# Conv-branch SiLU gate in `mix` rebuilt from Exp, add and reciprocal with its tiles spread over several steps, and the wait for the V output stores moved from `project` to `mix`

A Trainium2 kernel in raw Bass, reviewed for correctness before it was run.

## The reference

~~~python
import jax, jax.numpy as jnp
from jax import lax
import numpy as np
D_MODEL = 1024
BATCH = 1
SEQ = 512
DEPTH = 1
DEC_BATCH = 8
DEC_SEQ = 4
PAST_LEN = 256
PAGE_SIZE = 128
HEAD_DIM = 64
N_HEADS = 12
ATTN_WIDTH = N_HEADS * HEAD_DIM
CONV_CH = D_MODEL - ATTN_WIDTH
CONV_GROUPS = CONV_CH // HEAD_DIM
CONV_WIDTH = 31
IN_COLS = 3 * ATTN_WIDTH + 2 * CONV_CH
DILATIONS = ((128, 1), (512, 4), (2048, 16))
MAX_WINDOW = 2048
BAND_BLOCK = 128
ROPE_THETA = 10000.0
ATTN_SCALE = HEAD_DIM ** -0.5
NEG_INF = -1e30
N_KEYS = 128
N_EXPERTS = N_KEYS * N_KEYS
PEER_HEADS = 8
PEER_TOPK = 16
D_QUERY = 256
HALF_Q = D_QUERY // 2
PEER_CHUNK = 256
RMS_EPS = 1e-6
LN_EPS = 1e-5
kernel_name = 'hymba_conformer_dilated_peer_step'
def rms_norm(x, g):
    xf = x.astype(jnp.float32)
    y = xf * lax.rsqrt(jnp.mean(xf * xf, axis=-1, keepdims=True) + RMS_EPS)
    return (y * g.astype(jnp.float32)).astype(x.dtype)
def rope(x, pos):
    half = HEAD_DIM // 2
    inv = jnp.power(ROPE_THETA, -jnp.arange(half, dtype=jnp.float32) * (2.0 / HEAD_DIM))
    ang = pos.astype(jnp.float32)[:, None] * inv[None, :]
    cos = jnp.cos(ang)[None, :, None, :]
    sin = jnp.sin(ang)[None, :, None, :]
    xf = x.astype(jnp.float32)
    x1, x2 = xf[..., :half], xf[..., half:]
    return jnp.concatenate([x1 * cos - x2 * sin, x2 * cos + x1 * sin], axis=-1).astype(x.dtype)
def in_projection(h, w_in):
    p = h @ w_in
    lead = p.shape[:-1]
    q = p[..., :ATTN_WIDTH].reshape(lead + (N_HEADS, HEAD_DIM))
    k = p[..., ATTN_WIDTH:2 * ATTN_WIDTH].reshape(lead + (N_HEADS, HEAD_DIM))
    v = p[..., 2 * ATTN_WIDTH:3 * ATTN_WIDTH].reshape(lead + (N_HEADS, HEAD_DIM))
    u = p[..., 3 * ATTN_WIDTH:]
    g = u[..., :CONV_CH] * jax.nn.sigmoid(u[..., CONV_CH:])
    return q, k, v, g
def banded_branch(q, k, v, dil, reach):
    b, s, h, dh = q.shape
    L = s // dil
    n = b * dil
    Q = BAND_BLOCK
    nb = -(-L // Q)
    lp = nb * Q
    def to_sub(t):
        return t.reshape(b, L, dil, h, dh).transpose(0, 2, 1, 3, 4).reshape(n, L, h, dh)
    qs = jnp.pad(to_sub(q), ((0, 0), (0, lp - L), (0, 0), (0, 0))).reshape(n, nb, Q, h, dh)
    def key_blocks(t):
        t = jnp.pad(to_sub(t), ((0, 0), (Q, lp - L), (0, 0), (0, 0))).reshape(n, nb + 1, Q, h, dh)
        return jnp.concatenate([t[:, :-1], t[:, 1:]], axis=2)
    kb = key_blocks(k)
    vb = key_blocks(v)
    qi = jnp.arange(Q)[:, None]
    ki = jnp.arange(2 * Q)[None, :]
    dist = qi + Q - ki
    blk = jnp.arange(nb)[:, None, None]
    valid = (dist >= 0) & (dist <= reach) & (blk * Q - Q + ki >= 0)
    sc = jnp.einsum('nbqhd,nbkhd->nbhqk', qs, kb, preferred_element_type=jnp.float32) * ATTN_SCALE
    sc = jnp.where(valid[None, :, None], sc, NEG_INF)
    m = sc.max(axis=-1)
    p = jnp.exp(sc - m[..., None])
    l = p.sum(axis=-1)
    o = jnp.einsum('nbhqk,nbkhd->nbqhd', p, vb.astype(jnp.float32))
    def from_sub(t):
        t = t.reshape((n, lp) + t.shape[3:])[:, :L]
        t = jnp.swapaxes(t.reshape((b, dil, L) + t.shape[2:]), 1, 2)
        return t.reshape((b, s) + t.shape[3:])
    return from_sub(o), from_sub(jnp.swapaxes(m, 2, 3)), from_sub(jnp.swapaxes(l, 2, 3))
def gathered_branch(q, k_all, v_all, offset, dil, reach):
    t = q.shape[1]
    idx = offset + jnp.arange(t)[:, None] - dil * jnp.arange(reach + 1)[None, :]
    valid = idx >= 0
    idx = jnp.maximum(idx, 0)
    kg = k_all[:, idx]
    vg = v_all[:, idx]
    sc = jnp.einsum('bthd,btrhd->bthr', q, kg, preferred_element_type=jnp.float32) * ATTN_SCALE
    sc = jnp.where(valid[None, :, None, :], sc, NEG_INF)
    m = sc.max(axis=-1)
    p = jnp.exp(sc - m[..., None])
    l = p.sum(axis=-1)
    o = jnp.einsum('bthr,btrhd->bthd', p, vg.astype(jnp.float32))
    return o, m, l
def merge_branches(parts):
    m_all = jnp.stack([pm for _, pm, _ in parts])
    l_all = jnp.stack([pl for _, _, pl in parts])
    o_all = jnp.stack([po for po, _, _ in parts])
    w = jnp.exp(m_all - m_all.max(axis=0))
    den = (w * l_all).sum(axis=0)
    out = (w[..., None] * o_all).sum(axis=0) / den[..., None]
    return out.reshape(out.shape[:2] + (ATTN_WIDTH,))
def conformer_conv(g_hist, conv_w, conv_b, ln_g, ln_b):
    y = lax.conv_general_dilated(g_hist, conv_w[:, None, :].astype(g_hist.dtype), (1,), 'VALID',
                                 dimension_numbers=('NWC', 'WIO', 'NWC'),
                                 feature_group_count=CONV_CH)
    yf = (y + conv_b).astype(jnp.float32)
    mu = jnp.mean(yf, axis=-1, keepdims=True)
    var = jnp.mean(jnp.square(yf - mu), axis=-1, keepdims=True)
    yn = (yf - mu) * lax.rsqrt(var + LN_EPS) * ln_g.astype(jnp.float32) + ln_b.astype(jnp.float32)
    return (yn * jax.nn.sigmoid(yn)).astype(g_hist.dtype)
def peer(x, w_query, keys1, keys2, exp_u, exp_v):
    T, D = x.shape
    nc = -(-T // PEER_CHUNK)
    xs = jnp.pad(x, ((0, nc * PEER_CHUNK - T), (0, 0))).reshape(nc, PEER_CHUNK, D)
    k1 = keys1.astype(jnp.float32)
    k2 = keys2.astype(jnp.float32)
    def chunk_fn(xc):
        q = (xc @ w_query).astype(jnp.float32).reshape(PEER_CHUNK, PEER_HEADS, D_QUERY)
        s1 = jnp.einsum('chk,nk->chn', q[..., :HALF_Q], k1)
        s2 = jnp.einsum('chk,nk->chn', q[..., HALF_Q:], k2)
        v1, i1 = lax.top_k(s1, PEER_TOPK)
        v2, i2 = lax.top_k(s2, PEER_TOPK)
        cand = (v1[..., :, None] + v2[..., None, :]).reshape(PEER_CHUNK, PEER_HEADS, PEER_TOPK * PEER_TOPK)
        sc, ci = lax.top_k(cand, PEER_TOPK)
        e1 = jnp.take_along_axis(i1, ci // PEER_TOPK, axis=-1)
        e2 = jnp.take_along_axis(i2, ci % PEER_TOPK, axis=-1)
        eid = e1 * N_KEYS + e2
        gate = jax.nn.softmax(sc, axis=-1)
        act = jax.nn.gelu(jnp.einsum('chkd,cd->chk', exp_u[eid], xc, preferred_element_type=jnp.float32))
        out = jnp.einsum('chk,chkd->cd', gate * act, exp_v[eid].astype(jnp.float32))
        return out.astype(xc.dtype)
    return lax.map(chunk_fn, xs).reshape(nc * PEER_CHUNK, D)[:T]
def channel_block(x, g, w_query, keys1, keys2, exp_u, exp_v):
    h = rms_norm(x, g)
    y = peer(h.reshape(-1, D_MODEL), w_query, keys1, keys2, exp_u, exp_v)
    return x + y.reshape(x.shape)
def setup_inputs(seed: int = 0) -> dict:
    key = jax.random.key(seed)
    ks = jax.random.split(key, 20)
    w_buf = min(MAX_WINDOW, PAST_LEN)
    def nrm(k, shape, s):
        return s * jax.random.normal(k, shape, jnp.float32)
    return {
        'x_prompt': nrm(ks[0], (BATCH, SEQ, D_MODEL), 1.0),
        'x_sample': nrm(ks[1], (DEC_BATCH, DEC_SEQ, D_MODEL), 1.0),
        'cache_k': nrm(ks[2], (DEPTH, DEC_BATCH, w_buf, N_HEADS, HEAD_DIM), 1.0),
        'cache_v': nrm(ks[3], (DEPTH, DEC_BATCH, w_buf, N_HEADS, HEAD_DIM), 1.0),
        'state_conv': nrm(ks[4], (DEPTH, DEC_BATCH, CONV_WIDTH - 1, CONV_CH), 0.5),
        'norm1_g': 1.0 + nrm(ks[5], (DEPTH, D_MODEL), 0.01),
        'w_in': nrm(ks[6], (DEPTH, D_MODEL, IN_COLS), D_MODEL ** -0.5),
        'conv_w': nrm(ks[7], (DEPTH, CONV_WIDTH, CONV_CH), CONV_WIDTH ** -0.5),
        'conv_b': nrm(ks[8], (DEPTH, CONV_CH), 0.01),
        'conv_ln_g': 1.0 + nrm(ks[9], (DEPTH, CONV_CH), 0.01),
        'conv_ln_b': nrm(ks[10], (DEPTH, CONV_CH), 0.01),
        'w_out': nrm(ks[11], (DEPTH, D_MODEL, D_MODEL), D_MODEL ** -0.5),
        'norm2_g': 1.0 + nrm(ks[12], (DEPTH, D_MODEL), 0.01),
        'w_query': nrm(ks[13], (DEPTH, D_MODEL, PEER_HEADS * D_QUERY), D_MODEL ** -0.5),
        'sub_keys1': nrm(ks[14], (DEPTH, N_KEYS, HALF_Q), HALF_Q ** -0.5),
        'sub_keys2': nrm(ks[15], (DEPTH, N_KEYS, HALF_Q), HALF_Q ** -0.5),
        'expert_u': nrm(ks[16], (DEPTH, N_EXPERTS, D_MODEL), D_MODEL ** -0.5),
        'expert_v': nrm(ks[17], (DEPTH, N_EXPERTS, D_MODEL), 0.5),
        'final_g': 1.0 + nrm(ks[18], (D_MODEL,), 0.01),
    }
def reference(x_prompt, x_sample, cache_k, cache_v, state_conv, norm1_g, w_in, conv_w, conv_b,
              conv_ln_g, conv_ln_b, w_out, norm2_g, w_query, sub_keys1, sub_keys2,
              expert_u, expert_v, final_g):
    bp, s = x_prompt.shape[:2]
    t = x_sample.shape[1]
    w_buf = cache_k.shape[2]
    keep = min(MAX_WINDOW, s)
    pos_p = jnp.arange(s)
    pos_s = PAST_LEN + jnp.arange(t)
    yp, ys = x_prompt, x_sample
    nkp, nvp, ncp, nks, nvs, ncs = [], [], [], [], [], []
    for l in range(DEPTH):
        q, k, v, g = in_projection(rms_norm(yp, norm1_g[l]), w_in[l])
        q = rope(q, pos_p)
        k = rope(k, pos_p)
        attn = merge_branches([banded_branch(q, k, v, dil, win // dil) for win, dil in DILATIONS])
        g_hist = jnp.concatenate([jnp.zeros((bp, CONV_WIDTH - 1, CONV_CH), g.dtype), g], axis=1)
        c = conformer_conv(g_hist, conv_w[l], conv_b[l], conv_ln_g[l], conv_ln_b[l])
        yp = yp + jnp.concatenate([attn.astype(yp.dtype), c], axis=-1) @ w_out[l]
        yp = channel_block(yp, norm2_g[l], w_query[l], sub_keys1[l], sub_keys2[l], expert_u[l], expert_v[l])
        nkp.append(k[:, s - keep:])
        nvp.append(v[:, s - keep:])
        ncp.append(g_hist[:, -(CONV_WIDTH - 1):])
        q, k, v, g = in_projection(rms_norm(ys, norm1_g[l]), w_in[l])
        q = rope(q, pos_s)
        k = rope(k, pos_s)
        k_all = jnp.concatenate([cache_k[l], k], axis=1)
        v_all = jnp.concatenate([cache_v[l], v], axis=1)
        attn = merge_branches([gathered_branch(q, k_all, v_all, w_buf, dil, win // dil)
                               for win, dil in DILATIONS])
        g_hist = jnp.concatenate([state_conv[l], g], axis=1)
        c = conformer_conv(g_hist, conv_w[l], conv_b[l], conv_ln_g[l], conv_ln_b[l])
        ys = ys + jnp.concatenate([attn.astype(ys.dtype), c], axis=-1) @ w_out[l]
        ys = channel_block(ys, norm2_g[l], w_query[l], sub_keys1[l], sub_keys2[l], expert_u[l], expert_v[l])
        nks.append(k)
        nvs.append(v)
        ncs.append(g_hist[:, -(CONV_WIDTH - 1):])
    y_prompt = rms_norm(yp, final_g)
    y_sample = rms_norm(ys, final_g)
    return (y_prompt, y_sample, jnp.stack(nkp), jnp.stack(nvp), jnp.stack(ncp),
            jnp.stack(nks), jnp.stack(nvs), jnp.stack(ncs))
_drawn_inputs = setup_inputs
def setup_inputs(seed=0):
    import zlib
    import numpy as np
    out = dict(_drawn_inputs(seed))
    spreads = {}
    factors = {'norm1_g': 3.192,
     'conv_ln_g': 71.48,
     'conv_ln_b': 69.843,
     'final_g': 190.852,
     'conv_b': 4.051,
     'norm2_g': 22.762}
    for name, (base, spread) in spreads.items():
        noise = np.random.default_rng([zlib.crc32(name.encode()), seed]).standard_normal(out[name].shape)
        drawn = base * np.exp(spread * noise) if base else spread * noise
        out[name] = __import__('jax').numpy.asarray(drawn.astype(out[name].dtype))
    for name, factor in factors.items():
        out[name] = (out[name] * factor).astype(out[name].dtype)
    return out
~~~

## The kernel before

This version passed the check below.

Parts that the change does not touch are left out, as marked.

~~~python
from contextlib import ExitStack
import numpy as np
import concourse.bass as bass
from concourse import mybir
F32 = mybir.dt.float32
F32R = mybir.dt.float32r
BF16 = mybir.dt.bfloat16
U32 = mybir.dt.uint32
ALU = mybir.AluOpType
ACT = mybir.ActivationFunctionType
AX_X = mybir.AxisListType.X
P = 128
D = 1024
KT = D // P
SEQ = 512
DEC_B, DEC_T = 8, 4
NS = DEC_B * DEC_T
T = SEQ + NS
HT = T // 2
TILES = 5
ROWS = [P] * 4 + [NS]
HD, NH = 64, 12
AW = NH * HD
PAIRS = NH // 2
CH = D - AW
TAPS = 31
PAST = 256
CB = 256
NCB = (3 * AW + 2 * CH) // CB
NSK = PAST + NS
GROUP = 4
HALF = PAIRS // 2
HALF_W = HALF * P
SU = 2 * (DEC_B // GROUP)
NEG = -1.0e30
SCALE = HD ** -0.5
RMS_EPS, LN_EPS = 1e-6, 1e-5
DILATIONS = ((128, 1), (512, 4), (2048, 16))
PH, TOPK, NK = 8, 16, 128
SLOTS = PH * TOPK
HT8 = TOPK // 2
TAIL = TOPK + (HT8 - 1) * HT8
SUMS = TAIL + HT8
CG = 4
PARTS, GROUPS = 8, 4
NG = PARTS * GROUPS
PACK = 4
DT = 3 * P
END = P + DT
GT = 4
GB = 32
NB = DT // GB
TB = 8
BATCHES = DT // TB
HOTS = 3
IN_TURN = (4, 0, 1, 2, 3)
FIRST = NS + P
WQ_PARTS = 3
TOP = 229344
SUMS_AT_END = ((0, 0), (0, 1), (1, 0), (1, 1), (4, 0), (4, 1), (2, 0), (2, 1), (3, 0), (3, 1))
EARLY = RING = 32
IN_HEADS = {0: 1, 1: 2, 2: 2, 3: 2, 4: 2, 5: 2, 6: 2, 7: 11}
EARLY_BUFS = 3
IN_GATES = EARLY - sum(IN_HEADS.values())
RUN = sum(IN_HEADS.values()) - IN_HEADS[PH - 1]
RUN_ON_VECTOR = (0, 1, 2, 7, 8)
WHOLE = EARLY - IN_GATES
GEL_AT = TOP - RING * DT * 4
assert 0 < IN_GATES < NB - 1 and WHOLE % EARLY_BUFS == 0 and NB % 2 == 0
LEAD = EARLY + 1
V_BUFS = 4
P_BUFS = 4
LAST = 4
ROW_BUFS = 6
FETCHED = SLOTS + PH // PACK * TOPK
U_ENDS = NK - LEAD
COUNTS = [3] * (U_ENDS + 1) + [1] * (NK - U_ENDS - 1 - LAST - 1)
COUNTS = [n + int(i % 16 == 15 and i < U_ENDS) for i, n in enumerate(COUNTS)]
# ... lines 79 to 82 left out
TURN = next(t for t in range(NK) if first_row(t + 1) >= FETCHED)
# ... lines 84 to 99 left out
V_ORDER = (V_BUFS, 1, V_BUFS + 1, 2, 3, 0)
V_WIDE = U_ENDS + 2
# ... lines 102 to 115 left out
SEARCHES = searched(PH, 0)
def rope_tables():
# ... lines 118 to 121 left out
    pos[4, :NS] = PAST + np.tile(np.arange(DEC_T, dtype=np.float32), DEC_B)
# ... lines 123 to 170 left out
DUOS = ((9, 10), (0, 3), (1, 4), (2, 5), (6, 7), (8,))
PLACES = 6
PIECES = 4
HB = CB // 2
UNITS = [(b, i) for b in range(len(DUOS)) for i in range(TILES - 1)]
TAKEN = [[(b, i)] + ([(0, 4)] if (b, i) == (0, 3) else []) + ([(b + 1, 4)] if i == 3 and b + 1 < len(DUOS) else [])
         for b, i in UNITS]
EVICTED = [x for of in TAKEN for x in of]
TURNED = [x for x in EVICTED if x[0] < 4]
ROTATED = [x for x in TURNED if x[0]]
TAPS_AT = [0] * 6 + [2] * 10 + [7] * 4 + [4] * 4
# ... lines 182 to 187 left out
def project(nc, d, s):
    with ExitStack() as ctx:
        sb = lambda n, sh, dt=F32: ctx.enter_context(nc.sbuf_tensor(n, sh, dt))
        sem = lambda n: s.cleared.append(nc.alloc_semaphore("p_" + n)) or s.cleared[-1]
# ... lines 192 to 214 left out
        rot = Region(nc, s.v_at + 4 * AW * 4, s.v_at + TILES * AW * 4)("rot", [P, 2 * CB])
        s["wo_at"] = at - KT * D * 4
        proj_ps = [ctx.enter_context(nc.psum_tensor(f"proj{b}", [P, 512], F32)) for b in range(3)]
        turn_ps = [ctx.enter_context(nc.psum_tensor(f"turn{b}", [P, 512], F32)) for b in range(3)]
        samp_ps = [ctx.enter_context(nc.psum_tensor(f"samp{b}", [P, 512], F32)) for b in range(2)]
        ident_in, g1_in = sem("ident_in"), sem("g1_in")
        xs_in, xs_ready, s_done = sem("xs_in"), sem("xs_ready"), sem("s_done")
        x0_in, x_in, tab_in, hist_in = sem("x0_in"), sem("x_in"), sem("tab_in"), sem("hist_in")
        w_first = [sem(f"w_first{k}") for k in range(PIECES)]
        w_in = [sem(f"w_in{b}") for b in range(len(DUOS))]
        x_rounded, x_split, w_rounded, w_split = (sem(n) for n in ("x_rounded", "x_split", "w_rounded", "w_split"))
        squared, meaned, rooted, rstd_ready = sem("squared"), sem("meaned"), sem("rooted"), sem("rstd_ready")
        xtok_in = [sem(f"xtok_in{i}") for i in range(TILES)]
        block_done, evacuated = sem("block_done"), sem("evacuated")
        rot_ready, cos_ready, roped = sem("rot_ready"), sem("cos_ready"), sem("roped")
        g_ready = sem("g_ready")
        turned, turn_read = sem("turned"), sem("turn_read")
        k_stored = [sem(f"k_stored{b}") for b in range(3)]
        kept_stored, v_stored, g_stored = (sem(x + "_stored") for x in ("kept", "v", "g"))
        conv_in, tapped = sem("conv_in"), sem("tapped")
        halves_zero = sem("halves_zero")
        block = ctx.enter_context(nc.Block())
        ident, qT, kT, v, gp, gs, catT = s.ident, s.qT, s.kT, s.v, s.gp, s.gs, s.catT
        y, cw, cb = s.y, s.cw, s.cb
        def of_duo(x, b, *more):
            first = place_of(DUOS[b][0])
            return x[(slice(None), slice(first, first + len(DUOS[b])), *more)]
        @block.sync
        def _(sp):
            sp.dma_start(g1[:], d.g1).then_inc(g1_in, 16)
            sp.dma_start(xT[:, :, cols(0)], d.xT[:, :, cols(0)]).then_inc(x0_in, 16)
            sp.dma_start(xs[:], d.xT[:, :, cols(4)]).then_inc(xs_in, 16)
            n0 = DUOS[0][0]
            for n in range(PIECES):
                ks = slice(KT // PIECES * n, KT // PIECES * (n + 1))
                sp.dma_start(of_duo(w, 0, ks), d.w_in[n0:n0 + 2, :, ks].rearrange("n p k c -> p n k c")
                             ).then_inc(w_first[n], 16)
# ... lines 252 to 266 left out
            sp.dma_start(cb[:], d.conv_b).then_inc(conv_in, 16)
            sp.dma_start(d.out_cs[:, 0:TAPS - 1 - DEC_T], d.state_rows[:, DEC_T:TAPS - 1]).then_inc(kept_stored, 16)
            def store(b, i):
                r = ROWS[i]
                if b in (1, 2, 3):
                    e = ROTATED.index((b, i))
# ... lines 273 to 275 left out
                if b == 0 and i >= 3:
                    sp.wait_ge(g_ready, i + 1)
                    if i == 3:
                        sp.dma_start(d.out_cp, g[P - (TAPS - 1):P, 1]).then_inc(g_stored, 16)
                    else:
                        sp.dma_start(d.out_cs[:, TAPS - 1 - DEC_T:], g[0:NS, 0]).then_inc(g_stored, 16)
                if b == len(DUOS) - 1:
                    sp.wait_ge(evacuated, EVICTED.index((b, i)) + 1)
                    sp.dma_start(d.out_v[i * P:i * P + r], v[0:r, i]).then_inc(v_stored, 16)
            for n, (b, i) in enumerate(UNITS):
                if i == 0 and b and b + 2 < len(DUOS):
                    sp.wait_ge(block_done, n)
                    load(b + 2)
                if (b, i) == (3, 0):
                    sp.dma_start(pmask[:], d.pmask).then_inc(s.pmask_in, 16)
                for of in TAKEN[n]:
                    store(*of)
            sp.wait_ge(kept_stored, 16)
            for z in range(3):
                sp.wait_ge(k_stored[z], 16 * len(ROTATED[z::3]))
            sp.wait_ge(v_stored, 16 * TILES)
            sp.wait_ge(g_stored, 32)
            sp.wait_ge(hist_in, 16)
        @block.scalar
        def _(act):
            def round_x(k, a, b):
                nc.scalar.activation(x_high[:, k, a:b], xT[:, k, a:b], ACT.Copy, scale=g1[:, k:k + 1]
                                     ).then_inc(x_rounded, 1)
            def round_w(b, n):
                if b == 0:
                    act.wait_ge(w_first[n], 16)
                else:
                    act.wait_ge(w_in[b], 16 * len(DUOS[b]))
                ks = slice(KT // PIECES * n, KT // PIECES * (n + 1))
                nc.scalar.copy(of_duo(w_high, b, ks), of_duo(w, b, ks)).then_inc(w_rounded, 1)
            act.wait_ge(g1_in, 16)
            act.wait_ge(x0_in, 16)
            for k in range(KT):
                round_x(k, 0, P)
# ... lines 315 to 321 left out
            def evict(b, i):
                r = ROWS[i]
                bank = proj_ps[UNITS.index((b, i)) % 3] if i < 4 else samp_ps[b % 2]
                def out(to, src, at, f=ACT.Copy):
                    return nc.scalar.activation(to, src, f, scale=rstd[at:at + r, i:i + 1])
                if b == 0:
                    act.wait_ge(rstd_ready, 1)
# ... lines 329 to 335 left out
                for z, n in enumerate(DUOS[b]):
                    if b == 0:
                        to, f = ((u1, ACT.Copy), (sg, ACT.Sigmoid))[z]
                        to = to[0:r]
                    elif b < 4:
# ... lines 341 to 354 left out
            for n, (b, i) in enumerate(UNITS):
                if (b, i) == (3, 3):
                    act.wait_ge(g_stored, 32)
                for z in pieces_with(b, i):
                    round_w(b + 1, z)
# ... lines 360 to 370 left out
        def _(dve):
# ... lines 372 to 383 left out
            def square(i):
                dve.wait_ge(xtok_in[i], 16 if i < 4 else 64)
                nc.vector.tensor_tensor_reduce(out=xtok[i][:], in0=xtok[i][:], in1=xtok[i][:], scale=1.0, scalar=0.0,
                                               op0=ALU.mult, op1=ALU.add, accum_out=ss[:, i:i + 1]).then_inc(squared, 1)
            dve.wait_ge(g1_in, 16)
            dve.wait_ge(xs_in, 16)
# ... lines 390 to 399 left out
            dve.wait_ge(squared, TILES)
            nc.vector.tensor_scalar(ss[:], ss[:], 1.0 / D, RMS_EPS, ALU.mult, ALU.add).then_inc(meaned, 1)
            dve.wait_ge(rooted, 1)
            nc.vector.reciprocal(rstd[:], rstd[:]).then_inc(rstd_ready, 1)
            def rope(b, i):
                r, e = ROWS[i], ROTATED.index((b, i))
# ... lines 406 to 424 left out
                dve.wait_ge(rot_ready, 2 * (e + 1))
                nc.vector.tensor_tensor(out, out, rot[0:r], ALU.add).then_inc(roped, 1)
            def gate(i):
                r = ROWS[i]
# ... lines 429 to 450 left out
            def tap(n):
# ... lines 452 to 456 left out
                if k == 0:
                    nc.vector.tensor_scalar(acc, x, w, cb[:, c:c + 1], ALU.mult, ALU.add).then_inc(tapped, 1)
                else:
                    dve.wait_ge(tapped, n - 1)
                    nc.vector.scalar_tensor_tensor(out=acc, in0=x, scalar=w, in1=acc, op0=ALU.mult,
                                                   op1=ALU.add).then_inc(tapped, 1)
            for n, (b, i) in enumerate(UNITS):
                for z in pieces_with(b, i):
# ... lines 465 to 529 left out
def mix(nc, d, s):
# ... lines 531 to 533 left out
    U = len(units)
    assert U == 4 * NH + SU
    of_sample = [units.index((4, b)) for b in range(SU)]
    NORM_AT, GATE_AT = 32, 49
# ... lines 538 to 547 left out
    RING, DEEP = 2, 4
# ... lines 549 to 554 left out
    with ExitStack() as ctx:
        sb = lambda n, sh, dt=F32: ctx.enter_context(nc.sbuf_tensor(n, sh, dt))
        sem = lambda n: ctx.enter_context(nc.semaphore(n))
# ... lines 558 to 570 left out
        yt = sb("yt", [P, TILES, CH])
        yn = sb("yn", [P, TILES, CH])
        ysig = yt
        st = sb("st", [P, TILES, 6])
        mv = sb("mv", [P, TILES, 2])
        lr = sb("lr", [P, TILES])
        s_ps = [ctx.enter_context(nc.psum_tensor(f"s_ps{b}", [P, 512], F32)) for b in range(3)]
        t_ps = [ctx.enter_context(nc.psum_tensor(f"t_ps{b}", [P, 512], F32)) for b in range(2)]
        o_ps = [ctx.enter_context(nc.psum_tensor(f"o_ps{b}", [P, 512], F32)) for b in range(2)]
        c_ps = ctx.enter_context(nc.psum_tensor("c_ps", [P, 512], F32))
        assert nc.sbuf_base <= s.wo_at, nc.sbuf_base - s.wo_at
        mask_in, ln_in = sem("mask_in"), sem("ln_in")
        ck_in = [sem(f"ck_in{b}") for b in range(RING)]
        cv_in = [sem(f"cv_in{b}") for b in range(RING)]
        qbd_zero, qbd_ready = sem("qbd_zero"), sem("qbd_ready")
        scored, maxed, exped = sem("scored"), sem("maxed"), sem("exped")
        rden_ready = sem("rden_ready")
        turned, copied, summed, normed = sem("turned"), sem("copied"), sem("summed"), sem("normed")
        c_turned, c_taken = sem("c_turned"), sem("c_taken")
        tapped = sem("tapped")
        stats, aggr, eps_added = sem("stats"), sem("aggr"), sem("eps_added")
        rooted, lr_ready, centred = sem("rooted"), sem("lr_ready"), sem("centred")
        sig_ready, gated = sem("sig_ready"), sem("gated")
        block = ctx.enter_context(nc.Block())
        ident, qT, kT, v, gp, gs, catT = s.ident, s.qT, s.kT, s.v, s.gp, s.gs, s.catT
        y, cw, cb, pmask, pmask_in = s.y, s.cw, s.cb, s.pmask, s.pmask_in
        @block.sync
        def _(sp):
            sp.dma_start(smask[:], d.smask).then_inc(mask_in, 16)
            sp.dma_start(lng[:], spread(d.ln_g, [P, CH])).then_inc(ln_in, 16)
            sp.dma_start(lnb[:], spread(d.ln_b, [P, CH])).then_inc(ln_in, 16)
            for b in range(SU):
                of = slice(GROUP * (b // 2), GROUP * (b // 2 + 1))
                if b >= RING:
                    sp.wait_ge(scored, of_sample[b - RING] + 1)
                sp.dma_start(ckT[:, b % RING], d.ckT[of, :, HALF * (b % 2):HALF * (b % 2 + 1)].rearrange(
                    "g p j k -> p g j k")).then_inc(ck_in[b % RING], 16)
                if b >= RING:
                    sp.wait_ge(summed, of_sample[b - RING] + 1)
                for q in range(2):
                    sp.dma_start(cv[:, b % RING, q], d.cv[of, :, q, HALF_W * (b % 2):HALF_W * (b % 2 + 1)].rearrange(
                        "g p c -> p g c")).then_inc(cv_in[b % RING], 16)
                if b == 1:
                    sp.dma_start(s.wo[:], d.w_out).then_inc(s.wo_in, 16)
        @block.gpsimd
        def _(pool):
            nc.clear_and_free_semaphores(s.cleared)
            nc.gpsimd.memset(qbd[:], 0.0).then_inc(qbd_zero, 1)
            pool.wait_ge(qbd_zero, 1)
            for j in range(PAIRS):
                for hh in range(2):
                    a, r0 = 64 * hh, 8 * (j % HALF) + 4 * hh
                    src = (catT if hh else qT)[a:a + 64, j, SEQ:T]
                    nc.gpsimd.tensor_copy(qbd[a:a + 64, :, j, :, r0:r0 + DEC_T],
                                          src.rearrange("p (b g t) -> p b g t", g=GROUP, t=DEC_T)).then_inc(qbd_ready, 1)
            pool.wait_ge(qbd_ready, 2 * PAIRS)
        @block.tensor
        def _(pe):
            def score(u):
                i, h = units[u]
                if u >= 3:
                    pe.wait_ge(maxed, u - 2)
                n = keys(u)
# ... lines 634 to 697 left out
            def turn_gated(n):
                pe.wait_ge(gated, min(2 * n + 2, TILES))
                for i in range(2 * n, min(2 * n + 2, TILES)):
                    r = ROWS[i]
                    for c in range(2):
                        at = (i % 2) * CH + c * r
                        ins = pe.transpose(c_ps[:, at:at + r], yn[0:r, i, c * P:(c + 1) * P], ident[0:r, 0:r])
                return ins
            for t in range(U + 9):
# ... lines 707 to 712 left out
                for n, (at, what, args) in enumerate(turns):
                    if at == t:
                        wait(pe, c_taken, n)
                        by = {"heads": turn_heads, "sample": turn_sample, "conv": turn_conv, "gated": turn_gated}[what]
                        by(*args).then_inc(c_turned, 1)
        @block.scalar
        def _(act):
            def exp(u):
                n = keys(u)
                act.wait_ge(maxed, u + 1)
                nc.scalar.activation(pr[:, u % DEEP, 0:n], pr[:, u % DEEP, 0:n], ACT.Exp, bias=mx[:, u:u + 1],
                                     scale=-1.0, accum_out=den[:, u:u + 1]).then_inc(exped, 1)
            def copy(u):
                act.wait_ge(turned, u + 1)
                if u >= DEEP:
                    act.wait_ge(summed, u - DEEP + 1)
                if not sample(u):
                    n = keys(u)
                    nc.scalar.copy(prT[:, u % DEEP, 0:n], t_ps[u % 2][:, 0:n]).then_inc(copied, 1)
                else:
                    nc.scalar.copy(prT[:, u % DEEP, 0:PAST], t_ps[u % 2][:, 0:PAST])
                    nc.scalar.copy(prT[0:NS, u % DEEP, PAST:PAST + P], t_ps[u % 2][0:NS, PAST:PAST + P]).then_inc(copied, 1)
            for t in range(U + 3):
                if t < U:
                    exp(t)
                if t >= 3:
                    copy(t - 3)
                if t == NORM_AT + 6:
                    act.wait_ge(eps_added, 1)
                    nc.scalar.activation(lr[:], lr[:], ACT.Sqrt).then_inc(rooted, 1)
                if t == GATE_AT - 2:
                    for i in range(TILES):
                        act.wait_ge(centred, 2 * TILES + i + 1)
                        nc.scalar.activation(ysig[0:ROWS[i], i], yn[0:ROWS[i], i], ACT.Sigmoid
                                             ).then_inc(sig_ready, 1)
        @block.vector
        def _(dve):
            def row_max(u):
                i, h = units[u]
                n = keys(u)
                dve.wait_ge(scored, u + 1)
                if u == 0:
                    dve.wait_ge(pmask_in, 16)
                if u == of_sample[0]:
                    dve.wait_ge(mask_in, 16)
                if u >= DEEP:
                    dve.wait_ge(turned, u - DEEP + 1)
                mask = pmask[:, i, 0:n] if not sample(u) else smask[:, h // 2]
                nc.vector.tensor_tensor_reduce(out=pr[:, u % DEEP, 0:n], in0=s_ps[u % 3][:, 0:n], in1=mask,
                                               scale=1.0, scalar=3.0e38, op0=ALU.add, op1=ALU.min,
                                               accum_out=mx[:, u:u + 1]).then_inc(maxed, 1)
            def inverse(u):
                dve.wait_ge(exped, u + 1)
                nc.vector.reciprocal(rden[:, u:u + 1], den[:, u:u + 1]).then_inc(rden_ready, 1)
            def norm(u):
                i, h = units[u]
# ... lines 769 to 774 left out
                else:
                    if h >= 2:
                        dve.wait_ge(c_turned, turn_number("sample", h - 2) + 1)
                    out, src = attn_s[:, h % 2], o_ps[u % 2][:, 0:HALF_W]
                nc.vector.tensor_scalar(out, src, rden[:, u:u + 1], None, ALU.mult).then_inc(normed, 1)
            def taps(step):
                c = step // 2
                acc = y[:, c, SEQ:T]
                near = gs[:, c, :, 0:DEC_T]
                near = bass.AP(near.tensor, near.offset, [*near.ap, [1, TAPS]])
                term = yn[:].rearrange("p i c -> p (i c)")[:, 0:NS * TAPS].rearrange("p (b t k) -> p b t k", b=DEC_B, k=TAPS)
                if step % 2 == 0:
                    if c:
# ... lines 788 to 790 left out
                else:
# ... lines 792 to 794 left out
                    dve.wait_ge(tapped, 3 * c + 2)
                    nc.vector.tensor_scalar(acc, acc, cb[:, c:c + 1], None, ALU.add).then_inc(tapped, 1)
            def take_heads(i, b):
                n = 4 if b == 0 else 2
# ... lines 799 to 812 left out
            def take_gated(n):
                for i in range(2 * n, min(2 * n + 2, TILES)):
                    r, at = ROWS[i], (i % 2) * CH
                    ins = nc.vector.tensor_copy(catT[:, PAIRS:KT, cols(i)],
                                                c_ps[:, at:at + 2 * r].rearrange("p (c t) -> p c t", t=r))
                return ins
            def norm_y(step, i):
                r = ROWS[i]
                if step == 0:
                    if i == 0:
# ... lines 823 to 825 left out
                if step == 1:
                    dve.wait_ge(stats, i + 2)
                    nc.vector.bn_aggr(mv[0:r, i], st[0:r, i]).then_inc(aggr, 1)
                    if i == TILES - 1:
                        dve.wait_ge(aggr, TILES)
                        nc.vector.tensor_scalar(lr[:, 0:4], mv[:, 0:4, 1], LN_EPS, None, ALU.add)
                        nc.vector.tensor_scalar(lr[0:NS, 4:5], mv[0:NS, 4, 1:2], LN_EPS, None, ALU.add
                                                ).then_inc(eps_added, 1)
                if step == 2:
                    if i == 0:
                        dve.wait_ge(rooted, 1)
                        nc.vector.reciprocal(lr[:], lr[:]).then_inc(lr_ready, 1)
                        dve.wait_ge(lr_ready, 1)
                    nc.vector.tensor_scalar(yn[0:r, i], yt[0:r, i], mv[0:r, i, 0:1], lr[0:r, i:i + 1],
                                            ALU.subtract, ALU.mult).then_inc(centred, 1)
                if step in (3, 4):
                    dve.wait_ge(ln_in, 32)
                    dve.wait_ge(centred, TILES * (step - 3) + i + 1)
                    other, op = (lng, ALU.mult) if step == 3 else (lnb, ALU.add)
                    nc.vector.tensor_tensor(yn[0:r, i], yn[0:r, i], other[0:r], op).then_inc(centred, 1)
            def gate_y(i):
                r = ROWS[i]
                dve.wait_ge(sig_ready, i + 1)
                nc.vector.tensor_tensor(yn[0:r, i], yn[0:r, i], ysig[0:r, i], ALU.mult).then_inc(gated, 1)
            for t in range(U + 9):
                if t < U:
                    row_max(t)
                if 0 <= t - 2 < U:
                    inverse(t - 2)
                if t in (5, 7, 25, 27):
                    taps((5, 7, 25, 27).index(t))
                if 0 <= t - 5 < U:
                    norm(t - 5)
                for n, (at, what, args) in enumerate(turns):
                    if at == t:
                        dve.wait_ge(c_turned, n + 1)
                        by = {"heads": take_heads, "sample": take_sample, "conv": take_conv, "gated": take_gated}[what]
                        by(*args).then_inc(c_taken, 1)
                for n in range(2 * (t - NORM_AT), 2 * (t - NORM_AT) + 2):
                    if 0 <= n < 2 * TILES:
                        norm_y(n // TILES, n % TILES)
                    if 0 <= n - 4 - 2 * TILES < 3 * TILES:
                        norm_y((n - 4) // TILES, (n - 4) % TILES)
                    if 0 <= n - 2 * (GATE_AT - NORM_AT) < TILES:
                        gate_y(n - 2 * (GATE_AT - NORM_AT))
def route(nc, d, s):
    with ExitStack() as ctx:
# ... lines 873 to 905 left out
        sem = lambda n: ctx.enter_context(nc.semaphore(n))
# ... lines 907 to 942 left out
        banks = [ctx.enter_context(nc.psum_tensor(f"bank{b}", [P, 512], F32)) for b in range(8)]
# ... lines 944 to 963 left out
        GBANKS, SBANKS = 4, 2
        gates_kept = nc.dram_tensor("gates_kept", (NG, P, NB, CG * GB), F32, kind="Internal").ap()
# ... lines 966 to 1006 left out
        HALVES = 10
        TOPS = 5
# ... lines 1009 to 1043 left out
        def _(sp):
# ... lines 1045 to 1098 left out
            def load_gates(g):
                sp.wait_ge(gated, CG * (g - 1))
                src = gates_kept[g].rearrange("k b n -> k (b n)")
                sp.dma_start(gate[:, g % 2].rearrange("k b c t -> k (b c t)"), src).then_inc(gate_in[g % 2], 16)
            def load_back(n):
# ... lines 1104 to 1106 left out
                if n < TILES:
                    sp.dma_start(back[0:ROWS[n], n], d.x1[n * P:n * P + ROWS[n]]).then_inc(back_in, 16)
                else:
                    sp.dma_start(gf[:], spread(d.gf, [P, D])).then_inc(back_in, 16)
# ... lines 1111 to 1126 left out
            for n, i in enumerate((0, 1, 4, 2, 3)):
                sp.wait_ge(done, n + 1)
                sp.dma_start(d.out_y[i * P:i * P + ROWS[i]], back[0:ROWS[i], i]).then_inc(stored, 16)
            sp.wait_ge(stored, 16 * TILES)
        @block.tensor
# ... lines 1132 to 1317 left out
        def _(act):
# ... lines 1319 to 1334 left out
            for m, i in enumerate(IN_TURN):
# ... lines 1336 to 1348 left out
                act.wait_ge(inverted, m + 1)
                nc.scalar.activation(scaled_rows(m), x1[0:r, i], ACT.Copy, scale=rt[0:r, i:i + 1]).then_inc(scaled, 1)
            def head(n):
                it, hh = n // 2, n % 2
# ... lines 1353 to 1395 left out
            for q in early_after(PH - 1)[:-1]:
                gelu(q)
                if q == RUN + 7:
                    act.wait_ge(shifted, 2)
                    nc.scalar.activation(tops[:, 0:4], tops[:, 0:4], ACT.Exp)
                    nc.scalar.activation(tops[:, 4, PACK - 1::PACK], tops[:, 4, PACK - 1::PACK], ACT.Exp).then_inc(gate_exp, 1)
                if q + EARLY_BUFS < WHOLE:
                    round_u(q + EARLY_BUFS)
# ... lines 1404 to 1433 left out
            def round_p(t):
                act.wait_ge(gated, t + 1)
                wait(act, v_done, t - P_BUFS + 1)
                nc.scalar.copy(p_high[:, t % P_BUFS], slot(t)).then_inc(p_rounded, 1)
# ... lines 1438 to 1544 left out
        def _(dve):
# ... lines 1546 to 1578 left out
            for m, i in enumerate(IN_TURN):
# ... lines 1580 to 1583 left out
                for n in range(2):
# ... lines 1585 to 1588 left out
                    else:
                        dve.wait_ge(outed, 2 * i + n + 1)
                        more = banks[2 * (i % 2) + n][0:r]
                    nc.vector.tensor_tensor(x1[0:r, i, half], x1[0:r, i, half], more, ALU.add).then_inc(added, 1)
                if m == TILES - 1:
                    take(m - 1)
# ... lines 1595 to 1597 left out
                dve.wait_ge(rooted, m + 1)
                nc.vector.reciprocal(rt[0:r, i:i + 1], rt[0:r, i:i + 1]).then_inc(inverted, 1)
                if m == 2:
                    take(0)
# ... lines 1602 to 1653 left out
            def split(n):
# ... lines 1655 to 1662 left out
                wait(dve, place_step, 6 * n)
                nc.vector.tensor_scalar(row, p, 3, None, ALU.logical_shift_right).then_inc(place_step, 1)
                nc.vector.tensor_scalar(column, p, 7, None, ALU.bitwise_and).then_inc(place_step, 1)
                dve.wait_ge(place_step, 6 * n + 2)
                wait(dve, split_ready, 2 * n)
# ... lines 1668 to 1688 left out
            def decode(n):
                m = tiles_of(n)
                for half in range(2):
                    dve.wait_ge(picked, 2 * n + half + 1)
                    nc.vector.tensor_reduce(ef[:, half, 0:m, n], hit[:, half, 0:m].rearrange("p i k j -> p i j k"), AX_X,
                                            ALU.add).then_inc(decoded, 1)
            def head(n):
                m = tiles_of(n)
# ... lines 1697 to 1727 left out
            nc.vector.scalar_tensor_tensor(out=row_f[:, 0:SLOTS], in0=flat(ef[:, 0, 0]), scalar=float(NK),
                                           in1=flat(ef[:, 1, 0]), op0=ALU.mult, op1=ALU.add).then_inc(row_step, 1)
            nc.vector.scalar_tensor_tensor(out=row_f[:, SLOTS:].rearrange("p (h k) -> p h k", k=TOPK),
                                           in0=ef[:, 0, 4, packs], scalar=float(NK), in1=ef[:, 1, 4, packs],
                                           op0=ALU.mult, op1=ALU.add).then_inc(row_step, 1)
            dve.wait_ge(iota_f_in, 16)
            dve.wait_ge(half_step, HALVES * SEARCHES)
            nc.vector.tensor_copy(count[:], spread(iota_f[:].rearrange("p (k o) -> p k o", o=1), [P, NK, 2])
                                  ).then_inc(keys_made, 1)
            dve.wait_ge(gate_exp, 1)
            nc.vector.tensor_reduce(gsum[:, 0:4], tops[:, 0:4], AX_X, ALU.add).then_inc(gate_step, 1)
            nc.vector.tensor_reduce(gsum[:, 4, packs], tops[:, 4, packs], AX_X, ALU.add).then_inc(gate_step, 1)
            dve.wait_ge(gate_step, 3)
            nc.vector.reciprocal(gsum[:, 0:4], gsum[:, 0:4]).then_inc(gate_step, 1)
            dve.wait_ge(gate_step, 4)
            nc.vector.reciprocal(gsum[:, 4, packs], gsum[:, 4, packs]).then_inc(gate_step, 1)
            dve.wait_ge(gate_step, 5)
            for i in range(4):
# ... lines 1746 to 1761 left out
            dve.wait_ge(row_step, 2)
            nc.vector.tensor_scalar(row_u[:], row_f[:], 1.0, None, ALU.mult).then_inc(numbered, 1)
            dve.wait_ge(numbered, 1)
            def for_batch(x, n):
# ... lines 1766 to 1791 left out
            def multiply(t):
# ... lines 1793 to 1799 left out
                x = slot(t).rearrange("p (b t) -> p b t", t=GB)
                nc.vector.tensor_tensor(x, x, gate[:, g % 2, :, c], ALU.mult).then_inc(gated, 1)
            def coefficients():
                dve.wait_ge(dots_gelu, 1)
                nc.vector.tensor_tensor(dots[:], dots[:], w0[:], ALU.mult).then_inc(coef_ready, 1)
            def use_row(r):
# ... lines 1806 to 1813 left out
                else:
# ... lines 1815 to 1820 left out
                    nc.vector.scalar_tensor_tensor(out=acc, in0=row, scalar=dots[:, s_:s_ + 1], in1=acc,
                                                   op0=ALU.mult, op1=ALU.add).then_inc(row_used, 1)
            for t in range(-1, NK):
                for what, *at in steps(t):
# ... lines 1825 to 1834 left out
            def add_back(i, n):
# ... lines 1836 to 1838 left out
                if i == 0:
                    wait(dve, summed, n)
                    nc.vector.tensor_tensor(back[:, 0], back[:, 0], y0[:, n], ALU.add).then_inc(summed, 1)
                elif i == 4:
                    dve.wait_ge(joined_s, n + 1)
                    nc.vector.tensor_tensor(back[0:NS, 4, half], back[0:NS, 4, half], banks[6 + n][0:NS], ALU.add
                                            ).then_inc(summed, 1)
                else:
                    dve.wait_ge(y_done, 2 * (i - 1) + n + 1)
                    nc.vector.tensor_tensor(back[:, i, half], back[:, i, half], y_ps[2 * (i - 1) + n][:], ALU.add
                                            ).then_inc(summed, 1)
            def scale(i):
                x = ss[0:ROWS[i], i:i + 1]
                dve.wait_ge(end_squared, SUMS_AT_END.index((i, 0)) + 1)
                nc.vector.tensor_scalar(x, x, RMS_EPS, None, ALU.add).then_inc(end_meaned, 1)
            def gain(i):
                r, n = ROWS[i], SUMS_AT_END.index((i, 0)) // 2
                dve.wait_ge(end_rooted, n + 1)
                nc.vector.reciprocal(rt[0:r, i:i + 1], rt[0:r, i:i + 1]).then_inc(end_inverted, 1)
                dve.wait_ge(end_inverted, n + 1)
                nc.vector.scalar_tensor_tensor(out=back[0:r, i], in0=back[0:r, i], scalar=rt[0:r, i:i + 1],
# ... lines 1860 to 1862 left out
            add_back(1, 0)
            scale(0)
            add_back(1, 1)
            gain(0)
            scale(1)
            add_back(4, 0)
            add_back(4, 1)
            gain(1)
            scale(4)
            add_back(2, 0)
            gain(4)
            add_back(2, 1)
            scale(2)
            add_back(3, 0)
            gain(2)
            scale(3)
            add_back(3, 1)
            gain(3)
# ... lines 1881 to 1883 left out
def build(nc, d):
    with ExitStack() as ctx:
        def kept(stack, name, shape, dt=F32):
            return stack.enter_context(nc.sbuf_tensor(name, shape, dt))
        s = Names()
        s["ident"] = kept(ctx, "ident", [P, P])
        s["catT_at"] = -(-nc.sbuf_base // 32) * 32
        s["catT"] = kept(ctx, "catT", [P, KT, T])
        with ExitStack() as first:
            s["qT"] = kept(first, "qT", [P, PAIRS, T])
            s["kT_at"] = -(-nc.sbuf_base // 32) * 32
            s["kT"] = kept(first, "kT", [P, PAIRS, T])
            s["v_at"] = -(-nc.sbuf_base // 32) * 32
            s["v"] = kept(first, "v", [P, TILES, AW])
            s["gp"] = kept(first, "gp", [P, 2, TAPS - 1 + SEQ])
            s["gs"] = kept(first, "gs", [P, 2, DEC_B, TAPS - 1 + DEC_T])
            s["y"] = s.catT[:, PAIRS:KT]
            s["cw"], s["cb"] = kept(first, "cw", [P, 2, TAPS]), kept(first, "cb", [P, 2])
            s["pmask_in"] = ctx.enter_context(nc.semaphore("pmask_in"))
            s["cleared"] = []
            project(nc, d, s)
            s["wo"] = nc.alloc_sbuf_tensor_at("wo", [P, KT, D], F32, offset=s.wo_at)
            s["wo_in"] = ctx.enter_context(nc.semaphore("wo_in"))
            mix(nc, d, s)
        route(nc, d, s)
def kernel(x_prompt, x_sample, cache_k, cache_v, state_conv, norm1_g, w_in, conv_w, conv_b,
           conv_ln_g, conv_ln_b, w_out, norm2_g, w_query, sub_keys1, sub_keys2,
           expert_u, expert_v, final_g):
    import concourse.bacc as bacc
    from concourse.bass_utils import run_bass_kernel_spmd
    f = lambda a: np.asarray(a)
    c = np.ascontiguousarray
    cos, sin = rope_tables()
    x = np.concatenate([f(x_prompt).reshape(SEQ, D), f(x_sample).reshape(NS, D)])
    given = {
        "x": x,
        "xT": c(x.T.reshape(KT, P, T).transpose(1, 0, 2)),
        "g1": c(f(norm1_g).reshape(KT, P).T),
        "w_in": c(f(w_in)[0].reshape(KT, P, NCB, CB).transpose(2, 1, 0, 3)),
# ... lines 1923 to 1944 left out
        "iota": np.tile(np.arange(NK, dtype=np.float32), (P, 1)),
# ... lines 1946 to 1955 left out
    for name, a in given.items():
        d[name] = nc.dram_tensor(f"in_{name}", a.shape, F32, kind="ExternalInput").ap()
    for name, shape in outs.items():
        d[name] = nc.dram_tensor(name, shape, F32, kind="ExternalOutput").ap()
    d["x1"] = nc.dram_tensor("x1_kept", (T, D), F32, kind="Internal").ap()
# ... lines 1961 to 1969 left out
~~~

## The change

The gate of the conv branch used `ACT.Sigmoid` in the middle of a stream of softmax `ACT.Exp` calls, which costs activation-table switches. The change computes `exp(-x)` on the Scalar engine and finishes `1/(1+exp(-x))` on the Vector engine, with one tile per step so that the softmax pipeline is not held up. It also lets the stores of V to `out_v` drain during `mix`, by keeping `v_stored` alive past `project` and waiting for it at the end of `mix`.

~~~diff
--- before.py
+++ after.py
@@ -229,9 +229,10 @@
         rot_ready, cos_ready, roped = sem("rot_ready"), sem("cos_ready"), sem("roped")
         g_ready = sem("g_ready")
         turned, turn_read = sem("turned"), sem("turn_read")
         k_stored = [sem(f"k_stored{b}") for b in range(3)]
-        kept_stored, v_stored, g_stored = (sem(x + "_stored") for x in ("kept", "v", "g"))
+        kept_stored, g_stored = (sem(x + "_stored") for x in ("kept", "g"))
+        v_stored = s.v_stored
         conv_in, tapped = sem("conv_in"), sem("tapped")
         halves_zero = sem("halves_zero")
         block = ctx.enter_context(nc.Block())
         ident, qT, kT, v, gp, gs, catT = s.ident, s.qT, s.kT, s.v, s.gp, s.gs, s.catT
@@ -292,9 +293,8 @@
                     store(*of)
             sp.wait_ge(kept_stored, 16)
             for z in range(3):
                 sp.wait_ge(k_stored[z], 16 * len(ROTATED[z::3]))
-            sp.wait_ge(v_stored, 16 * TILES)
             sp.wait_ge(g_stored, 32)
             sp.wait_ge(hist_in, 16)
         @block.scalar
         def _(act):
@@ -589,9 +589,9 @@
         c_turned, c_taken = sem("c_turned"), sem("c_taken")
         tapped = sem("tapped")
         stats, aggr, eps_added = sem("stats"), sem("aggr"), sem("eps_added")
         rooted, lr_ready, centred = sem("rooted"), sem("lr_ready"), sem("centred")
-        sig_ready, gated = sem("sig_ready"), sem("gated")
+        sig_ready, sig_step, gated = sem("sig_ready"), sem("sig_step"), sem("gated")
         block = ctx.enter_context(nc.Block())
         ident, qT, kT, v, gp, gs, catT = s.ident, s.qT, s.kT, s.v, s.gp, s.gs, s.catT
         y, cw, cb, pmask, pmask_in = s.y, s.cw, s.cb, s.pmask, s.pmask_in
         @block.sync
@@ -611,8 +611,9 @@
                     sp.dma_start(cv[:, b % RING, q], d.cv[of, :, q, HALF_W * (b % 2):HALF_W * (b % 2 + 1)].rearrange(
                         "g p c -> p g c")).then_inc(cv_in[b % RING], 16)
                 if b == 1:
                     sp.dma_start(s.wo[:], d.w_out).then_inc(s.wo_in, 16)
+            sp.wait_ge(s.v_stored, 16 * TILES)
         @block.gpsimd
         def _(pool):
             nc.clear_and_free_semaphores(s.cleared)
             nc.gpsimd.memset(qbd[:], 0.0).then_inc(qbd_zero, 1)
@@ -739,13 +740,12 @@
                     copy(t - 3)
                 if t == NORM_AT + 6:
                     act.wait_ge(eps_added, 1)
                     nc.scalar.activation(lr[:], lr[:], ACT.Sqrt).then_inc(rooted, 1)
-                if t == GATE_AT - 2:
-                    for i in range(TILES):
-                        act.wait_ge(centred, 2 * TILES + i + 1)
-                        nc.scalar.activation(ysig[0:ROWS[i], i], yn[0:ROWS[i], i], ACT.Sigmoid
-                                             ).then_inc(sig_ready, 1)
+                if 0 <= t - GATE_AT + 4 < TILES:
+                    i = t - GATE_AT + 4
+                    act.wait_ge(centred, 2 * TILES + i + 1)
+                    nc.scalar.activation(ysig[0:ROWS[i], i], yn[0:ROWS[i], i], ACT.Exp, scale=-1.0).then_inc(sig_ready, 1)
         @block.vector
         def _(dve):
             def row_max(u):
                 i, h = units[u]
@@ -845,8 +845,12 @@
                     nc.vector.tensor_tensor(yn[0:r, i], yn[0:r, i], other[0:r], op).then_inc(centred, 1)
             def gate_y(i):
                 r = ROWS[i]
                 dve.wait_ge(sig_ready, i + 1)
+                nc.vector.tensor_scalar(ysig[0:r, i], ysig[0:r, i], 1.0, None, ALU.add).then_inc(sig_step, 1)
+                dve.wait_ge(sig_step, 2 * i + 1)
+                nc.vector.reciprocal(ysig[0:r, i], ysig[0:r, i]).then_inc(sig_step, 1)
+                dve.wait_ge(sig_step, 2 * i + 2)
                 nc.vector.tensor_tensor(yn[0:r, i], yn[0:r, i], ysig[0:r, i], ALU.mult).then_inc(gated, 1)
             for t in range(U + 9):
                 if t < U:
                     row_max(t)
@@ -1900,8 +1904,9 @@
             s["y"] = s.catT[:, PAIRS:KT]
             s["cw"], s["cb"] = kept(first, "cw", [P, 2, TAPS]), kept(first, "cb", [P, 2])
             s["pmask_in"] = ctx.enter_context(nc.semaphore("pmask_in"))
             s["cleared"] = []
+            s["v_stored"] = ctx.enter_context(nc.semaphore("v_stored"))
             project(nc, d, s)
             s["wo"] = nc.alloc_sbuf_tensor_at("wo", [P, KT, D], F32, offset=s.wo_at)
             s["wo_in"] = ctx.enter_context(nc.semaphore("wo_in"))
             mix(nc, d, s)
~~~

## The check

The check is the build for the chip, then a run in the instruction-level simulator with its race detector on. The run must end, and the outputs must be finite and agree with the reference within bounds. The ways it can end:

A. it passes
B. a data race: two accesses to the same memory (SBUF, PSUM or DRAM) that nothing orders, a PSUM bank conflict among them
C. a semaphore race: a wait that different increments can meet, or an increment or clear that is not ordered with a wait and can change what the wait sees
D. deadlock or hang: instructions wait on each other for ever, whether the build finds the cycle, the simulator stops, or the run times out
E. NaN or inf turns up in an output or on the way
F. wrong values: finite, but they differ from the reference by more than the check allows
G. a read of memory that was never written or still holds another tile's data, or an access out of bounds
H. the build refuses the kernel: no space, an operand or instruction that the hardware rules do not allow, or a check of the builder such as low-precision accumulation
I. the chip stops the program with an error

## The review, before the run

**Range of the new exponential (least trusted).** `nc.scalar.activation(ysig[0:ROWS[i], i], yn[0:ROWS[i], i], ACT.Exp, scale=-1.0)` has no max subtraction and no clamp. At this point `yn` is the layer-norm output after `lng` and `lnb`.

- `setup_inputs` multiplies `conv_ln_g` by 71.48, so gains are about 71.5. It multiplies `conv_ln_b` by 69.843, so biases have a spread of about 0.7.
- Hence `yn` is about 71.5·z with z of unit variance per token. fp32 `exp` overflows once its argument passes about 88.7, which is z below about −1.24.
- For roughly normal z that is about 10 % of 544·256 = 139,264 elements, or some 15,000 infinities. The extreme arguments are above 300.

What follows is benign arithmetically. `inf + 1 = inf`, `reciprocal(inf) = 0`, and a finite `yn` times 0 is −0. The reference there is about −1e-37 or smaller, so the outputs stay finite and agree. No `inf * 0` or `inf - inf` occurs, so no NaN follows.

The question is whether the simulator tolerates an infinite instruction result. `ACT.Sigmoid` never exposed one. The visible kernel elsewhere keeps its values finite: `NEG = -1.0e30`, `scalar=3.0e38`, and an Exp with the row extremum as bias. A finiteness check on intermediate writes would stop the run at the first gate Exp.

**Exp to gate counts.** Step 4 of `norm_y` runs at n = 24+i, so at Vector steps t = 44, 44, 45, 45, 46. Scalar issues tile i at t = 45+i and waits for `centred >= 11+i`. `gate_y(i)` runs at n = 34+i, so at t = 49, 49, 50, 50, 51, and needs Scalar steps 45 to 49. The Scalar loop reaches t = 54, so all five tiles are issued.

**Deadlock.** The latest edge is `gate_y(4)` at t = 51, needing Scalar t = 49. That step first runs `exp(49)`, which needs `maxed >= 50` from Vector t = 49, and `copy(46)`, which needs `turned >= 47` and `summed >= 43`. Vector takes its turns before `gate_y` in each step, so the gated transposes must sit at t ≥ 50, 51 and 52. That is later than the Tensor work they depend on. No cycle appears, though the exact `turns` positions are in omitted lines.

**`ysig = yt` alias.** Exp overwrites `yt[i]`. `centred >= 11` implies all five step-2 reads of `yt` have completed. Safe.

**In-place chain.** The add raises `sig_step` to 2i+1, the reciprocal to 2i+2, and each next instruction waits for exactly that value. This supplies the same-engine read-after-write wait that the Trainium skill's "VectorE: DVE Perf Modes" page requires. The multiply writes `yn` only after `sig_ready`, so Scalar has finished reading it. Transposes still wait for `gated`. Safe.

**`v_stored`.** Five stores give 80, and `sp.wait_ge(s.v_stored, 16 * TILES)` waits for 80. The semaphore now comes from `build`'s `ctx` and is no longer in `s.cleared`, so Pool's `clear_and_free_semaphores` cannot clear it under a pending increment. `pmask_in` already crosses the two phases in this way.

**V buffer.** `v` belongs to `first`, so `mix` cannot allocate over it, and the visible uses in `mix` do not write it. The `rot` overlay on V's last tile is used only in `project`, before that tile is evacuated. `route` reuses the space only after `mix`'s block ends, behind the new wait. No race found.

**Other waits in `project`.** `kept_stored`, `k_stored`, `g_stored` and `hist_in` keep theirs. Safe.

**Shapes and initialisation.** Every new operand is cut to `0:ROWS[i]`, so tile 4 touches only 32 rows. All of those are written beforehand. Operands are fp32 in SBUF with matching start partitions.

**Build.** There are no new buffers and one net extra semaphore in each of `mix` (plus the carried one) and `route`. Exp without an explicit bias is already used in `route`. Nothing is likely to be refused.

The orderings and counts close. The unclamped exponential does not: it produces infinities on these inputs, and only a lenient simulator would let them by.

Chances: A 34 %, B 3 %, C 1 %, D 2 %, E 56 %, F 2 %, G 1 %, H 1 %, I 0 %.

Forecast: E

## The result

The version produced NaN or inf.

~~~text
NonfiniteError: dt.float32@yn_set:[[1280, 128], [1, 256]]_acted has 3271 nonfinite elements, 9.9822998046875%
~~~

## The repair

A later version passed the same check. Against the failing version:

~~~diff
--- before.py
+++ after.py
@@ -27,18 +27,19 @@
 PAST = 256
 CB = 256
 NCB = (3 * AW + 2 * CH) // CB
 NSK = PAST + NS
 GROUP = 4
 HALF = PAIRS // 2
 HALF_W = HALF * P
 SU = 2 * (DEC_B // GROUP)
 NEG = -1.0e30
+MOST = 87.0
 SCALE = HD ** -0.5
 RMS_EPS, LN_EPS = 1e-6, 1e-5
 DILATIONS = ((128, 1), (512, 4), (2048, 16))
 PH, TOPK, NK = 8, 16, 128
 SLOTS = PH * TOPK
 HT8 = TOPK // 2
 TAIL = TOPK + (HT8 - 1) * HT8
 SUMS = TAIL + HT8
 CG = 4
@@ -584,19 +585,19 @@
         cv_in = [sem(f"cv_in{b}") for b in range(RING)]
         qbd_zero, qbd_ready = sem("qbd_zero"), sem("qbd_ready")
         scored, maxed, exped = sem("scored"), sem("maxed"), sem("exped")
         rden_ready = sem("rden_ready")
         turned, copied, summed, normed = sem("turned"), sem("copied"), sem("summed"), sem("normed")
         c_turned, c_taken = sem("c_turned"), sem("c_taken")
         tapped = sem("tapped")
         stats, aggr, eps_added = sem("stats"), sem("aggr"), sem("eps_added")
         rooted, lr_ready, centred = sem("rooted"), sem("lr_ready"), sem("centred")
-        sig_ready, sig_step, gated = sem("sig_ready"), sem("sig_step"), sem("gated")
+        negated, sig_ready, sig_step, gated = sem("negated"), sem("sig_ready"), sem("sig_step"), sem("gated")
         block = ctx.enter_context(nc.Block())
         ident, qT, kT, v, gp, gs, catT = s.ident, s.qT, s.kT, s.v, s.gp, s.gs, s.catT
         y, cw, cb, pmask, pmask_in = s.y, s.cw, s.cb, s.pmask, s.pmask_in
         @block.sync
         def _(sp):
             sp.dma_start(smask[:], d.smask).then_inc(mask_in, 16)
             sp.dma_start(lng[:], spread(d.ln_g, [P, CH])).then_inc(ln_in, 16)
             sp.dma_start(lnb[:], spread(d.ln_b, [P, CH])).then_inc(ln_in, 16)
             for b in range(SU):
@@ -737,20 +738,20 @@
                 if t < U:
                     exp(t)
                 if t >= 3:
                     copy(t - 3)
                 if t == NORM_AT + 6:
                     act.wait_ge(eps_added, 1)
                     nc.scalar.activation(lr[:], lr[:], ACT.Sqrt).then_inc(rooted, 1)
                 if 0 <= t - GATE_AT + 4 < TILES:
                     i = t - GATE_AT + 4
-                    act.wait_ge(centred, 2 * TILES + i + 1)
-                    nc.scalar.activation(ysig[0:ROWS[i], i], yn[0:ROWS[i], i], ACT.Exp, scale=-1.0).then_inc(sig_ready, 1)
+                    act.wait_ge(negated, i + 1)
+                    nc.scalar.activation(ysig[0:ROWS[i], i], ysig[0:ROWS[i], i], ACT.Exp).then_inc(sig_ready, 1)
         @block.vector
         def _(dve):
             def row_max(u):
                 i, h = units[u]
                 n = keys(u)
                 dve.wait_ge(scored, u + 1)
                 if u == 0:
                     dve.wait_ge(pmask_in, 16)
                 if u == of_sample[0]:
@@ -837,18 +838,21 @@
                         nc.vector.reciprocal(lr[:], lr[:]).then_inc(lr_ready, 1)
                         dve.wait_ge(lr_ready, 1)
                     nc.vector.tensor_scalar(yn[0:r, i], yt[0:r, i], mv[0:r, i, 0:1], lr[0:r, i:i + 1],
                                             ALU.subtract, ALU.mult).then_inc(centred, 1)
                 if step in (3, 4):
                     dve.wait_ge(ln_in, 32)
                     dve.wait_ge(centred, TILES * (step - 3) + i + 1)
                     other, op = (lng, ALU.mult) if step == 3 else (lnb, ALU.add)
                     nc.vector.tensor_tensor(yn[0:r, i], yn[0:r, i], other[0:r], op).then_inc(centred, 1)
+                if step == 4:
+                    dve.wait_ge(centred, 2 * TILES + i + 1)
+                    nc.vector.tensor_scalar(ysig[0:r, i], yn[0:r, i], -1.0, MOST, ALU.mult, ALU.min).then_inc(negated, 1)
             def gate_y(i):
                 r = ROWS[i]
                 dve.wait_ge(sig_ready, i + 1)
                 nc.vector.tensor_scalar(ysig[0:r, i], ysig[0:r, i], 1.0, None, ALU.add).then_inc(sig_step, 1)
                 dve.wait_ge(sig_step, 2 * i + 1)
                 nc.vector.reciprocal(ysig[0:r, i], ysig[0:r, i]).then_inc(sig_step, 1)
                 dve.wait_ge(sig_step, 2 * i + 2)
                 nc.vector.tensor_tensor(yn[0:r, i], yn[0:r, i], ysig[0:r, i], ALU.mult).then_inc(gated, 1)
             for t in range(U + 9):
~~~

## Which parts matter

Each of these was run through the same check:

- only the part of the repair at lines 36 to 36 (from `SCALE = HD ** -0.5`) of the failing version: produced NaN or inf, as before
- only the part of the repair at lines 593 to 593 (from `sig_ready, sig_step, gated = sem("sig_ready"), sem("sig_step"), sem("g`) of the failing version: produced NaN or inf, as before
- the repair without its part at lines 746 to 747 (from `act.wait_ge(centred, 2 * TILES + i + 1)`) of the failing version: produced NaN or inf, as before
- the repair without its part at lines 846 to 846 (from `def gate_y(i):`) of the failing version: deadlocked ("DeadlockException: Deadlock detected! / simulate(): machine quiescent with 8 timeline(s) still parked — deadlock: /   core 0 I-2439: parked on SemWait { wait: SyncWait { sync_type: semaphore, id: 164, ant_name: Some("copied"), wait_mode: sem_ge_imm, wait_value: Some(44), wait_reg: None }, receive_overhead_ns: 12 }")

## Why

**The fault.** The change replaces `ACT.Sigmoid` with `nc.scalar.activation(ysig[0:ROWS[i], i], yn[0:ROWS[i], i], ACT.Exp, scale=-1.0)`. Nothing keeps the argument below the overflow point. The softmax Exp in the same block takes a row extremum as its bias, but this one has neither a bias nor a clamp.

**The arithmetic.** `yn` is the layer-norm output after `lng` and `lnb`. `setup_inputs` scales `conv_ln_g` by 71.48 and `conv_ln_b` by 69.843, so `yn` is about 71.5·z plus a bias with a spread of about 0.7. In fp32, exp(−yn) overflows once −yn passes about 88.7, that is where z is below about −1.24. For a roughly normal z that is about 10.7 % of the elements.

The tool reports 3271 elements, 9.98 %, which is 3271 of 128·256 = 32768. The pattern `[[1280, 128], [1, 256]]` has a row of TILES·CH = 5·256 elements, 128 partitions and 256 columns. That is one full tile of `yn`, and the suffix `_acted` fits the result of an activation on it. The 32-row tile 4 is excluded. No offset is printed, so the message does not say which of tiles 0 to 3 it was.

**What removes it.** Two parts of the repair work together.

- In step 4, `nc.vector.tensor_scalar(ysig[0:r, i], yn[0:r, i], -1.0, MOST, ALU.mult, ALU.min)` writes min(−yn, 87) and raises `negated`.
- The Scalar lines then wait for `negated` and take Exp of `ysig`, no longer of `yn`.

exp(87) is about 6e37, so neither the Exp nor the add of 1 overflows. The reciprocal is about 1.6e-38, still a normal fp32 number. The clamp alters the gate only where the sigmoid is already below about 1.7e-38. An element of −300 becomes about −5e-36 instead of essentially zero. This cures the overflow rather than hiding it.

**What the runs decide.**

- Without the Scalar part (lines 746 to 747) the NaN or inf remains, because Exp still reads the unclamped `yn`.
- Without the Vector part (line 846) nothing raises `negated`. Scalar first executes `act.wait_ge(negated, i + 1)` at t = GATE_AT − 4 = 45, after `copy(42)` has brought `copied` to 43. `copy(43)` comes later in Scalar's order, at t = 46, and is never reached. That agrees with the parked wait on `copied` for 44. The code of that waiter is among the omitted lines and its engine is not printed.
- The constant `MOST` alone and the semaphore line alone change nothing. They only supply names to the two working parts.

**What has nothing to do with it.** The `v_stored` move, the spreading of the tiles over steps and the `sig_step` chain are untouched by the repair, and the repaired version passes with them.

**Not settled.** The run stopped at the Exp, so whether the failing version's final outputs would have agreed with the reference is not run.

## On a chip

Probably only the checker objects: with ordinary arithmetic inf + 1 stays inf, its reciprocal is 0, and a finite `yn` times 0 is zero, close to the reference. This rests on the code's arithmetic. The Trainium skill's "ScalarE: Activation LUTs" page says that +Inf gives +Inf for exp and that out-of-range inputs are clamped, but neither it nor anything else shown states what exp returns for a large finite argument, or what VectorE's reciprocal returns for inf.

## The review in hindsight

The review was right and forecast E, at 56 %. The deciding step was to carry the input scales through to the new instruction: "Hence `yn` is about 71.5·z", and from there to overflow at "z below about −1.24" and "about 10 %" of the elements. The tool counted 9.98 % in one tile.

It also separated two questions correctly. By ordinary arithmetic the steps after the infinity are benign, so the forecast depended on whether an infinite intermediate result is refused. The run answers that: the error names the result of the activation, not an output.

Its closure of the other suspicions also holds. The counts on `centred`, `sig_ready`, `sig_step` and `v_stored`, and the `ysig = yt` alias, appear in the repaired version and pass there. In that version the Exp waits on `negated`, which is raised behind the same `centred` wait.

One sentence is terse but holds as a count of the semaphores held: "one net extra semaphore in each of `mix` (plus the carried one) and `route`". The change adds `sig_step` in `mix` and moves `v_stored` to `build`. `route` gains no semaphore of its own but runs while `v_stored` is still held, which is the extra one there.

## What to carry to other kernels

When a bounded activation such as sigmoid is rewritten with a bare exp, work out the range of its argument from the real input scales, and compare it with about 88.7 for fp32. A result that would become harmless a few instructions later can still stop the run, because the simulator here rejected the infinite intermediate itself. Clamp the argument before the exp, at a bound where the reciprocal is still a normal number, and make sure that the exp really reads the clamped tile: the run without that part failed as before.
